# A change to a kernel

A Trainium2 kernel in raw Bass. Each change is traced through the code before it is run; then its result is given, and at the end why.

## The inputs

From the reference program:

~~~python
D_MODEL = 1024
BATCH = 1
SEQ = 256
DEPTH = 1
MIX_WIDTH = D_MODEL
CONV_CH = MIX_WIDTH // 2
RWKV_CH = MIX_WIDTH - CONV_CH
RWKV_HEAD = 64
RWKV_HEADS = RWKV_CH // RWKV_HEAD
CONV_WIDTH = 31
LORA_W = 64
LORA_A = 64
LORA_G = 128
RWKV_PROJ = 3 * RWKV_CH + LORA_W + LORA_A + LORA_G
IN_PROJ = 2 * CONV_CH + RWKV_PROJ
RWKV_SPLITS = [RWKV_CH, 2 * RWKV_CH, 3 * RWKV_CH, 3 * RWKV_CH + LORA_W, 3 * RWKV_CH + LORA_W + LORA_A]
PEER_HEADS = 8
PEER_NKEYS = 128
PEER_EXPERTS = PEER_NKEYS * PEER_NKEYS
PEER_DQ = 256
PEER_TOPK = 16
PEER_CHUNK = 128
RMS_EPS = 1e-6
LN_EPS = 1e-5
GN_EPS = 64e-5
F32 = jnp.float32
HEAD_DIM = 128
DSA_HEADS = 4
MOBA_HEADS = 4
IDX_HEADS = 8
IDX_DIM = 64
DSA_TOPK_MAX = 256
MOBA_BLOCK = 256
MOBA_TOPK = 3
D_FF = -(-8 * D_MODEL // 768) * 256
ROPE_THETA = 10000.0
EPS = 1e-6
NEG = -1e30
DSA_Q_BLOCK = 128
MOBA_Q_BLOCK = 32
DSA_W = DSA_HEADS * HEAD_DIM
MOBA_W = MOBA_HEADS * HEAD_DIM
IN_W = sum(IN_SIZES)
N_MOD = 6
def setup_inputs(seed=0):
    out = dict(first_inputs(seed))
    for name, value in second_inputs(seed + 1).items():
        if name != "x":
            out[name + "_2"] = value
    return out
def setup_inputs(seed=0):
    import zlib
    import numpy as np
    out = dict(_drawn_inputs(seed))
    spreads = {}
    factors = {'norm_mix_g': 4.509,
     'conv_dw_b': 5.268,
     'conv_ln_w': 6.759,
     'conv_ln_b': 6.914,
     'rwkv_w2': 2.905,
     'rwkv_a0': 4.147,
     'rwkv_k_k': 3.416,
     'rwkv_k_a': 3.591,
     'rwkv_gn_w': 7.424,
     'rwkv_gn_b': 7.369,
     'norm_ffn_g': 8.0,
     'g_mix_norm_2': 5.077,
     'g_ffn_norm_2': 4.07,
     'g_q_dsa_2': 8.0,
     'g_k_dsa_2': 8.0,
     'g_q_moba_2': 8.0,
     'g_k_moba_2': 8.0}
    for name, (base, spread) in spreads.items():
        noise = np.random.default_rng([zlib.crc32(name.encode()), seed]).standard_normal(out[name].shape)
        drawn = base * np.exp(spread * noise) if base else spread * noise
        out[name] = __import__('jax').numpy.asarray(drawn.astype(out[name].dtype))
    for name, factor in factors.items():
        out[name] = (out[name] * factor).astype(out[name].dtype)
    return out
~~~

## The kernel

This version passes the check below. Parts that the changes do not touch are left out, as marked.

~~~python
from contextlib import ExitStack
import numpy as np
import concourse.bass as bass
from concourse import mybir
ALU = mybir.AluOpType
ACT = mybir.ActivationFunctionType
F32 = mybir.dt.float32
U32 = mybir.dt.uint32
F32R = mybir.dt.float32r
AX_X = mybir.AxisListType.X
P = 128
D = 1024
KT = D // P
T = 256
TT = T // P
CH = 512
# ... lines 17 to 19 left out
C = 64
NC = T // C
HEADS, NKEYS, TOPK = 8, 128, 16
NSEL = HEADS * TOPK
DSA_TOPK = 64
FF = 2816
FT = FF // P
HD = 128
# ... lines 28 to 30 left out
RING = 4
SLOT = KT * 512
# ... lines 33 to 48 left out
    _n += _w
NCONST = _n
SLOTS = {}
# ... lines 52 to 58 stand in the diff
def shape_constants():
    c = np.zeros((P, NCONST), np.float32)
    def put(name, a):
# ... lines 62 to 78 left out
    rope = np.zeros((P, SLOT), np.float32)
    for n, dim in enumerate((HD, 64)):
# ... lines 81 to 83 left out
        rope[:, n * 512:n * 512 + T] = np.tile(np.cos(ang), (reps, 1))
        rope[:, n * 512 + T:n * 512 + 512] = np.tile(np.sin(ang), (reps, 1))
# ... lines 86 to 95 left out
def build(nc, xT_in, vecs_in, consts_in, slots_in, experts_in, out):
    with ExitStack() as ctx:
        def sb(name, shape, dt=F32):
            return ctx.enter_context(nc.sbuf_tensor(name, shape, dt))
        def sem(name):
            return ctx.enter_context(nc.semaphore(name))
        psum = [ctx.enter_context(nc.psum_tensor(f"bank{i}", [P, 512], F32)) for i in range(8)]
        ring_at = -(-nc.sbuf_base // 32) * 32
        ring = sb("ring", [P, RING, SLOT])
        xT = sb("xT", [P, KT, T])
        uT = sb("uT", [P, KT, T])
# ... lines 107 to 109 left out
        mod1 = sb("mod1", [P, 48])
        mod2 = sb("mod2", [P, 48])
        gain = sb("gain", [P, 4, KT])
        csil = sb("csil", [P, 2, KT])
        rstd = sb("rstd", [P, T])
        epsc = sb("epsc", [P, 4])
# ... lines 116 to 133 left out
        def vcol(name, j=0, n=1):
            return vec[:, VCOL[name] + j:VCOL[name] + j + n]
        ident, ones, bones = cst("ident"), cst("ones"), cst("bones")
        slot_loaded = [sem(f"slot_loaded{i}") for i in range(RING)]
        slot_used = [sem(f"slot_used{i}") for i in range(RING)]
        def slot(n, width=512, kts=KT, rounded=False):
            return (ring_r if rounded else ring)[:, n % RING, 0:kts * width].rearrange("p (k n) -> p k n", k=kts)
        def wait_slot(eng, n):
            eng.wait_ge(slot_loaded[n % RING], 16 * (n // RING + 1))
        def free_slot(ins, n):
            ins.then_inc(slot_used[n % RING], 1)
        def load_slots(eng, first, last):
            for n in range(first, min(last, NSLOTS)):
                if n >= RING:
                    eng.wait_ge(slot_used[n % RING], n // RING)
                eng.dma_start(ring[:, n % RING, :], slots_in[n]).then_inc(slot_loaded[n % RING], 16)
        def after(name, part=None):
            o, w = SLOTS[name]
            return o + (w if part is None else part) + RING
# ... lines 153 to 161 left out
        seq_v, seq_a, seq_g = sem("seq_v"), sem("seq_a"), sem("seq_g")
        chains = {}
        def chain(key, eng, s):
            if key not in chains:
                chains[key] = Chain(eng, s)
            chains[key].eng = eng
            return chains[key]
# ... lines 169 to 201 left out
        with nc.Block() as block:
            @block.sync
            def _(sp):
                sp.dma_start(vec[:], vecs_in).then_inc(in_ready, 16)
                load_slots(sp, 0, 2)
                sp.dma_start(con[:], consts_in).then_inc(in_ready, 16)
                sp.dma_start(xT[:], xT_in).then_inc(in_ready, 16)
                load_slots(sp, 2, after("ada"))
            @block.scalar
            def _(act):
                act.wait_ge(in_ready, 48)
                act.activation(csil[:, 0, :], vcol("c", 0, 8), ACT.Silu).then_inc(c_ready, 1)
                act.activation(csil[:, 1, :], vcol("c_2", 0, 8), ACT.Silu).then_inc(c_ready, 1)
                for q in range(4):
                    act_mod_row(act, q)
            @block.tensor
            def _(pe):
                pe.wait_ge(c_ready, 2)
                pe_mod(pe, 0, 4)
            @block.vector
            def _(dve):
                v = chain("v", dve, seq_v)
                for j, e in enumerate((RMS_EPS, LN_EPS, GN_EPS, 1.0)):
                    v(dve.memset(epsc[:, j:j + 1], e))
                dve.wait_ge(in_ready, 48)
                dve.wait_ge(gv_col, 4)
                v(dve.tensor_tensor(mod1[:, 0:16], psum[7][:, 0:16], vcol("ada_b", 0, 16), ALU.add))
# ... lines 229 to 263 stand in the diff
        xs = area(3598, NPROJ, T)
        ypad = area(7182, CT, TAPS - 1 + T)
        split_hi, split_lo, split_xhi, split_xlo = (sem("split_" + x) for x in ("hi", "lo", "xhi", "xlo"))
        class Split:
# ... lines 268 to 281 left out
            def weights(self, i, rounded=False):
                n, width, col, _ = self.pieces[i]
# ... lines 284 to 292 left out
            def act_hi(self, act, i):
                if i < len(self.pieces):
                    wait_slot(act, self.pieces[i][0])
                    if i >= self.buffers:
                        act.wait_ge(self.mm, self.pieces[i - self.buffers][3] + 1)
                    act.copy(self.hi[:, i % self.buffers], self.weights(i)).then_inc(split_hi, 1)
# ... lines 299 to 324 left out
        LEAD = 3
# ... lines 326 to 328 left out
        mean, var = area(9984, T), area(10240, T)
        cv_acc, cv_sq, cv_mm, cv_sd, cv_out = (sem(f"cv_{x}") for x in ("acc", "sq", "mm", "sd", "out"))
# ... lines 331 to 333 left out
        with nc.Block() as block:
            @block.sync
            def _(sp):
                load_slots(sp, after("ada"), after("ada2"))
            @block.gpsimd
            def _(pool):
                pool.memset(pB[:, :, 0:1], 0.0).then_inc(in_zero, 1)
                pool.memset(ypad[:, :, 0:TAPS - 1], 0.0).then_inc(in_zero, 1)
            @block.tensor
            def _(pe):
                for i, (s, col) in enumerate(w_in_tiles):
                    if i >= 5:
                        pe.wait_ge(in_ev, i - 4)
                    dst = psum[i % 5][:, 0:T]
# ... lines 348 to 366 left out
            def _(act):
                s0 = SLOTS["w_in"][0]
                win.act_start(act)
                for i in range(22):
                    win.act_hi(act, i + LEAD)
                    act.wait_ge(in_mm, i + 1)
                    src = psum[i % 5][:, 0:T]
                    if i % 4 == 3 or i == 21:
                        act.sem_inc(slot_used[(s0 + i // 4) % RING], 1)
# ... lines 376 to 379 left out
                    else:
                        ins = act.copy(pB[:, i - 8, 1:], src)
                    ins.then_inc(in_ev, 1)
                for q in (4, 5):
                    act_mod_row(act, q)
# ... lines 385 to 391 stand in the diff
            def _(dve):
                v = chain("v", dve, seq_v)
                win.dve_start(dve)
                for i in range(LEAD, SPLIT):
# ... lines 396 to 400 left out
                for j in range(TAPS):
                    for ct in range(CT):
                        n = j * CT + ct
                        src, wc = ypad[:, ct, j:j + T], vcol("conv_dw_w", n)
# ... lines 405 to 412 left out
                dve.wait_ge(cv_mm, 1)
                v(dve.tensor_scalar(mean, psum[0][:, 0:T], 1.0 / CH, None, ALU.mult))
# ... lines 415 to 422 stand in the diff
                                               ALU.mult, ALU.mult))
                    dve.tensor_scalar(mixT[:, ct, :], mixT[:, ct, :], vcol("conv_ln_b", ct), None,
                                      ALU.add).then_inc(cv_out, 1)
# ... lines 426 to 432 left out
        bv = area(B0 + 14336, CT, T)
# ... lines 434 to 436 left out
        T2, T3, T4 = uT[:, 0:4, :], uT[:, 4:8, :], mixT[:, 4:8, :]
        th = area(B0 + 18448, T)
        sg = area(B0 + 18704, T)
        assert B0 + 18960 <= ARENA
# ... lines 441 to 447 stand in the diff
                load_slots(sp, after("ada2"), after("ada3"))
            @block.gpsimd
            def _(pool):
                g = chain("g", pool, seq_g)
                for b in (BDk, BDb, BDc, BDr, BDv):
                    g(pool.memset(b[0:64, :, :, 1, :], 0.0))
                    g(pool.memset(b[64:128, :, :, 0, :], 0.0))
                pool.memset(dec[:, :, :, 0:1], 1.0).then_inc(rw["zero"], 1)
                pool.wait_ge(rw["xs"], NPROJ)
                for hh in range(2):
                    s = slice(64 * hh, 64 * hh + 64)
                    g(pool.tensor_copy(BDv[s, :, :, hh, :], by_chunk(xs[s, 8:12, :])))
            @block.vector
            def _(dve):
                v = chain("v", dve, seq_v)
                for i in (12, 13, *range(12)):
                    dve.scalar_tensor_tensor(xs[:, i, :], xs[:, i, :], vcol("rwkv_mu", i), pB[:, i, 1:T + 1],
                                             ALU.mult, ALU.add).then_inc(rw["xs"], 1)
# ... lines 466 to 470 left out
                dve.tensor_tensor(bv, T4, T4, ALU.mult).then_inc(rw["sq"], 1)
                dve.wait_ge(rw["sigw"], CT)
                v(dve.tensor_scalar(T2, T0, -float(np.exp(np.float64(-0.5))), None, ALU.mult))
                for ct in range(CT):
                    dve.tensor_tensor_scan(T3[:, ct, :], cst("chunk"), T2[:, ct, :], 0.0, ALU.mult,
                                           ALU.add).then_inc(rw["L"], 1)
                dve.wait_ge(rw["a"], CT)
                dve.wait_ge(rw["L"], CT)
                for ct in range(CT):
                    v(dve.tensor_scalar(T0[:, ct, :], T1[:, ct, :], -1.0, vcol("rwkv_k_a", ct), ALU.add, ALU.mult))
                v(dve.scalar_tensor_tensor(T0, T0, 1.0, k, ALU.add, ALU.mult))
# ... lines 482 to 490 stand in the diff
                dve.wait_ge(rw["zero"], 1)
                for ct in range(CT):
                    dve.tensor_tensor(RH[:, ct, :, 0, :], by_chunk(T4)[:, ct], dec[:, ct, :, 0:C], ALU.mult).then_inc(rw["kap"], 1)
                    dve.tensor_tensor(RH[:, ct, :, 1, :], by_chunk(r)[:, ct], dec[:, ct, :, 1:], ALU.mult).then_inc(rw["rs"], 1)
                dve.tensor_tensor(bS.rearrange("p a b c -> p a (b c)"), T1, T3, ALU.mult).then_inc(rw["bs"], 1)
# ... lines 496 to 499 left out
                dve.wait_ge(rw["bonus"], 2)
# ... lines 501 to 504 left out
            def _(act):
                act.wait_ge(rw["xs"], 2)
                act.activation(th[0:64], xs[0:64, 12, :], ACT.Tanh).then_inc(rw["th"], 1)
                act.activation(sg, xs[:, 13, :], ACT.Sigmoid).then_inc(rw["sg"], 1)
                for ct in range(CT):
                    act.wait_ge(rw["lora"], ct // 2 + 1)
                    col = slice((ct % 2) * T, (ct % 2 + 1) * T)
                    act.activation(T0[:, ct, :], psum[ct // 2][:, col], ACT.Sigmoid,
                                   bias=vcol("rwkv_w0", ct)).then_inc(rw["sigw"], 1)
                    act.activation(T1[:, ct, :], psum[2 + ct // 2][:, col], ACT.Sigmoid,
                                   bias=vcol("rwkv_a0", ct)).then_inc(rw["a"], 1)
                for h in range(2):
                    act.wait_ge(rw["g"], h + 1)
# ... lines 518 to 527 stand in the diff
                        act.wait_ge(rw["L"], ct + 1)
                        if sign < 0:
                            act.wait_ge(rw["D"], ct + 1)
                        act.activation(dec[:, ct, :, 1:] if sign > 0 else by_chunk(T3)[:, ct], by_chunk(T3)[:, ct],
                                       ACT.Exp, scale=float(sign)).then_inc(rw["D"], 1)
                act_mod_row(act, 7)
                act_mod_row(act, 8)
                act.wait_ge(rw["kap"], CT)
                act.wait_ge(rw["rs"], CT)
                act.wait_ge(rw["bs"], 1)
# ... lines 538 to 602 left out
        sq = area(512, NC, CT, C)
        rc_mm, rc_ev, rc_zero, rc_half, rc_sum, rc_var, rc_sd = (sem(f"rc_{x}") for x in ("mm", "ev", "zero", "half", "sum", "var", "sd"))
        def two(bank, n=P):
# ... lines 606 to 615 left out
        with nc.Block() as block:
            @block.gpsimd
            def _(pool):
                g = chain("g", pool, seq_g)
                for n in names:
                    if n not in ("tb", "tk"):
                        g(pool.memset(mat[n][0:64, :, C:P], 0.0))
                        g(pool.memset(mat[n][64:128, :, 0:C], 0.0))
                for a in (RP[0][:, :, 0, :], WM[0][:, :, 0, :], RP[1][:, :, 1, :], WM[1][:, :, 1, :]):
                    g(pool.memset(a[0:64, :, C:P], 0.0))
                    g(pool.memset(a[64:128, :, 0:C], 0.0))
                g(pool.memset(Ybd, 0.0))
                pool.memset(Ss, 0.0).then_inc(rc_zero, 1)
# ... lines 629 to 692 left out
            def _(dve):
# ... lines 694 to 697 left out
                for c in range(NC):
# ... lines 699 to 702 left out
                    def tiles(h):
# ... lines 704 to 708 left out
                    def last(ins):
                        ins.then_inc(rc_ev, 1)
                    def copy(k, dst):
                        for h in HALVES:
                            last(dve.tensor_copy(dst[:, tiles(h)], two(begin(k, h))))
# ... lines 714 to 780 left out
                mu, vr, sd = (st[:, i].rearrange("p n c -> p (n c)") for i in range(3))
# ... lines 782 to 807 left out
                v(dve.scalar_tensor_tensor(gain[:, 1, :], mod1[:, 32:40], 1.0, vcol("norm_ffn_g", 0, 8), ALU.add, ALU.mult))
            @block.scalar
            def _(act):
                act.wait_ge(rc_var, 1)
# ... lines 812 to 818 stand in the diff
                        x_split)
            with nc.Block() as block:
                @block.sync
                def _(sp):
                    load_slots(sp, *load)
                @block.tensor
# ... lines 825 to 837 stand in the diff
                    if not x_split:
                        sp3.dve_x(dve)
                    for i in range(1, LEAD):
                        sp3.dve_lo(dve, i)
                    for i, (s, _) in enumerate(tiles):
                        sp3.dve_lo(dve, i + LEAD)
                        dve.wait_ge(mm, i + 1)
                        dve.scalar_tensor_tensor(xT[:, i, :], psum[i][:, 0:T], gates[:, i:i + 1], xT[:, i, :],
                                                 ALU.mult, ALU.add).then_inc(ev, 1)
                        if i == len(tiles) - 1 or tiles[i + 1][0] != s:
                            dve.sem_inc(slot_used[(s0 + s) % RING], 1)
        eight = [(i // 4, (i % 4) * P) for i in range(8)]
# ... lines 850 to 856 stand in the diff
        wq_mm, wq_ev, ut_mm = sem("wq_mm"), sem("wq_ev"), sem("ut_mm")
        wq = Split([(SLOTS["w_q"][0] + i // 4, 512, (i % 4) * P, i) for i in range(NHP)], KT, uT, 6144, wq_mm)
        with nc.Block() as block:
            @block.sync
            def _(sp):
                load_slots(sp, after("w_out"), after("w_q"))
            @block.tensor
            def _(pe):
                for tt in range(TT):
                    for h in range(2):
                        for j in range(4):
                            ins = pe.transpose(psum[4 + 2 * tt + h][:, j * P:(j + 1) * P],
                                               uT[:, 4 * h + j, tt * P:(tt + 1) * P], ident)
                        ins.then_inc(ut_mm, 1)
                for i in range(NHP):
                    if i >= 4:
                        pe.wait_ge(wq_ev, i - 3)
                    wq.pe_products(pe, i, psum[i % 4][:, 0:T]).then_inc(wq_mm, 1)
            @block.vector
            def _(dve):
                wq.dve_start(dve)
                for i in range(LEAD, NHP):
                    wq.dve_lo(dve, i)
# ... lines 880 to 913 left out
            def _(sp):
                load_slots(sp, after("w_q"), after("mod2"))
# ... lines 916 to 1010 left out
        ptok = area(6144, TT, D)
        assert ROWS_AT + GRING * 2 * D <= ARENA and ROWS_AT >= 6144 + TT * D
        pe_copied = sem("pe_copied")
# ... lines 1014 to 1020 stand in the diff
                dve.tensor_copy(prob2, prob.rearrange("p t h k -> p t (h k)"))
                dve.tensor_copy(expert2, expert)
        LOOPS = NSEL // BODY
        with nc.Block() as block:
            @block.gpsimd
            def _(pool):
                for tt in range(TT):
                    with pool.Fori(0, LOOPS) as i:
                        for half in range(2):
# ... lines 1030 to 1034 left out
                            pool.sem_inc(turn, 1)
# ... lines 1036 to 1065 left out
            def _(act):
                for tt in range(TT):
                    with act.Fori(0, LOOPS) as i:
                        for q in range(BODY):
                            act.wait_ge(dotted, i * BODY + (tt * NSEL + q + 1))
                            act.activation(hgel[:, q:q + 1], hdot[:, q:q + 1], ACT.Gelu).then_inc(gelued, 1)
            @block.tensor
            def _(pe):
# ... lines 1074 to 1076 left out
                pe.sem_inc(rows_used, GRING)
# ... lines 1078 to 1086 left out
        with nc.Block() as block:
            @block.scalar
            def _(act):
# ... lines 1090 to 1095 stand in the diff
                for b in range(4):
                    for kk in range(2):
                        for tt in range(TT):
                            k = 2 * b + kk
# ... lines 1100 to 1119 stand in the diff
        sgate = area(7424, 2 * KT, T)
        wi = area(11520, TT, HEADS)
        IDX_SCALE = (8 ** -0.5) * (64 ** -0.5)
        full = slice(0, P)
        def item(kind, s, col, dst, func=ACT.Copy, scale=1.0):
            return kind, s, col, dst, func, scale
        items = [item("feat", 0, i * P, qk[:, i, :]) for i in range(4)]
        items += [item("feat", 1, i * P, qk[:, 4 + i, :]) for i in range(4)]
        items += [item("token", 2, tt, vtok[:, 0, tt, :]) for tt in range(TT)]
        items += [item("feat", 3, i * P, qki[:, i, :]) for i in range(4)]
        items += [item("key", 4, 0, qki[:, 4, :])]
        items += [item("weight", 4, tt, wi[:, tt, :], scale=IDX_SCALE) for tt in range(TT)]
# ... lines 1132 to 1138 stand in the diff
        with nc.Block() as block:
            @block.sync
            def _(sp):
                load_slots(sp, after("mod2"), after("w_in2"))
            @block.tensor
            def _(pe):
                s0 = SLOTS["w_in2"][0]
                for n, (kind, s, col, *_) in enumerate(items):
# ... lines 1147 to 1150 left out
                    bank, w = psum[n % 8], slot(s0 + s)
                    if kind == "feat":
                        wi2.pe_products(pe, i2_feat.index(n), bank[:, 0:T]).then_inc(i2_mm, 1)
# ... lines 1154 to 1165 left out
            def _(act):
                s0 = SLOTS["w_in2"][0]
                wi2.act_start(act)
                for n, (kind, s, col, dst, func, scale) in enumerate(items):
                    if kind == "feat":
                        wi2.act_hi(act, i2_feat.index(n) + LEAD)
                    act.wait_ge(i2_mm, n + 1)
                    if n == len(items) - 1 or items[n + 1][1] != s:
                        act.sem_inc(slot_used[(s0 + s) % RING], 1)
                    width = {"feat": T, "key": T, "token": CH, "weight": HEADS}[kind]
                    act.activation(dst, psum[n % 8][:, 0:width], func, scale=scale).then_inc(i2_ev, 1)
            @block.vector
            def _(dve):
                wi2.dve_start(dve)
                for i in range(LEAD, len(i2_feat)):
                    wi2.dve_lo(dve, i)
        if STOP == "w_in2":
            return
        rope = slot(SLOTS["rope"][0], P, 32).rearrange("p k n -> p (k n)")
        cos, sin = (rope[:, 0:T], rope[:, 512:512 + T]), (rope[:, T:512], rope[:, 512 + T:1024])
        causal = rope[:, 1024:1536].rearrange("p (t s) -> p t s", t=TT)
        rot = (rope[:, 1536:1664], rope[:, 1664:1792])
        rs = area(11552, 16, T)
        ro = area(15648, 4, 2, T)
# ... lines 1190 to 1205 stand in the diff
                    for j in range(2):
                        if g < 3:
                            if 2 * g + j == 5:
                                continue
                            l, r = rot[1], qki[:, 2 * g + j, :]
                        elif g < 11:
                            l, r = ones, rs[:, 2 * (g - 3) + j, :]
                        else:
# ... lines 1214 to 1227 stand in the diff
                v = chain("v", dve, seq_v)
                def rotate(g, x, n, which, base):
# ... lines 1230 to 1236 stand in the diff
                    dve.tensor_tensor(x, x, t, ALU.add).then_inc(hr["fin"], 1)
                for g in range(3):
# ... lines 1239 to 1246 stand in the diff
                for i in range(8):
                    rotate(11 + i, qk[:, 2 * i:2 * i + 2, :], 2, 0, "rev")
        if STOP == "rope":
            return
        relu = area(0 + 15648, 4, T)
# ... lines 1252 to 1255 left out
        ix_mm, ix_relu, ix_acc, ix_top = sem("ix_mm"), sem("ix_relu"), sem("ix_acc"), sem("ix_top")
        width = [P * (tt + 1) for tt in range(TT)]
        with nc.Block() as block:
            @block.tensor
            def _(pe):
# ... lines 1261 to 1270 stand in the diff
                    tt = n // HEADS
# ... lines 1272 to 1279 stand in the diff
                    tt, h = n // HEADS, n % HEADS
                    dve.wait_ge(ix_relu, n + 1)
                    if h:
                        dve.wait_ge(ix_acc, n)
                    dst = score[:, tt, 0:width[tt]]
                    prev = causal[:, tt, 0:width[tt]] if h == 0 else dst
                    dve.scalar_tensor_tensor(dst, relu[:, n % 4, 0:width[tt]], wi[:, tt, h:h + 1], prev,
                                             ALU.mult, ALU.add).then_inc(ix_acc, 1)
                dve.wait_ge(ix_acc, TT * HEADS)
                count = 0
                for r in range(DSA_TOPK // 8):
                    for op in range(2):
                        for tt in range(TT):
                            src = score if r == 0 else left
# ... lines 1294 to 1314 left out
        at = {x: sem("at_" + x) for x in ("s", "sm", "max", "exp", "rec", "p", "t", "pT", "o", "oT")}
        def what(n):
            b, h, tt = n // 8, n // 2 % 4, n % 2
            return b, h, tt, width[tt]
# ... lines 1319 to 1325 stand in the diff
                    b, h, tt, w = what(n)
                    if n >= 4:
                        pe.wait_ge(at["sm"], n - 3)
                    pe.matmul(psum[n % 4][:, 0:w], qk[:, 8 * b + h, tt * P:(tt + 1) * P], qk[:, 8 * b + 4 + h, 0:w],
                              start=True, stop=True).then_inc(at["s"], 1)
                def flips(n):
                    b, h, tt, w = what(n)
                    pe.wait_ge(at["p"], n + 1)
                    if n >= 2:
                        pe.wait_ge(at["pT"], n - 1)
# ... lines 1336 to 1338 left out
                    ins.then_inc(at["t"], 1)
                def values(n):
                    b, h, tt, w = what(n)
                    pe.wait_ge(at["pT"], n + 1)
# ... lines 1343 to 1376 left out
                dve.sem_inc(slot_used[SLOTS["rope"][0] % RING], 1)
            @block.scalar
            def _(act):
                for n in range(NI + 3):
# ... lines 1381 to 1385 left out
                    if 2 <= n < NI + 2:
                        m, w = n - 2, what(n - 2)[3]
                        act.wait_ge(at["t"], m + 1)
                        if m >= 2:
                            act.wait_ge(at["o"], m - 1)
                        act.copy(pT[:, m % 2, 0:w], psum[4 + m % 2][:, 0:w]).then_inc(at["pT"], 1)
                    if n >= 3:
                        b, h, tt, w = what(n - 3)
                        act.wait_ge(at["o"], n - 2)
                        act.copy(mixT[:, 4 * b + h, tt * P:(tt + 1) * P], psum[6 + (n - 3) % 2][:, 0:P]).then_inc(at["oT"], 1)
# ... lines 1396 to 1398 left out
        gated = area(17696, 4, T)
        br_mm, br_ev, br_t = sem("br_mm"), sem("br_ev"), sem("br_t")
        wbr = Split([(SLOTS["w_br"][0] + n // 8, D, (n % 8) * P, n) for n in range(16)], 4, mixT, 19840, br_mm)
# ... lines 1402 to 1408 stand in the diff
                    if n >= 8:
                        pe.wait_ge(br_ev, n - 7)
                    wbr.pe_products(pe, n, psum[n % 8][:, 0:T], 4 * (n // 8)).then_inc(br_mm, 1)
            @block.scalar
            def _(act):
                wbr.act_start(act)
                for n in range(LEAD, 16):
                    wbr.act_hi(act, n)
            @block.vector
            def _(dve):
                s0 = SLOTS["w_br"][0]
                wbr.dve_start(dve)
                for n in range(16):
# ... lines 1422 to 1424 left out
                    if m == 7:
                        dve.sem_inc(slot_used[(s0 + b) % RING], 1)
                    dst = gated[:, m % 4, :] if b else merged[:, m, :]
                    if b and m >= 4:
                        dve.wait_ge(br_t, m - 3)
                    dve.tensor_tensor(dst, psum[n % 8][:, 0:T], sgate[:, n, :], ALU.mult).then_inc(br_ev, 1)
                    if b:
                        dve.wait_ge(br_ev, n + 1)
                        dve.tensor_tensor(merged[:, m, :], merged[:, m, :], dst, ALU.add).then_inc(br_t, 1)
# ... lines 1434 to 1440 stand in the diff
        wgu = Split([(SLOTS["w_gu"][0] + n // 4, 512, (n % 4) * P, n) for n in range(4 * NGU)], KT, uT, 5632, gu_mm)
        ffh, ffl = area(15872, FT, T, rounded=True), area(21504, FT, T, rounded=True)
        ff_hi = sem("ff_hi")
        with nc.Block() as block:
            @block.sync
            def _(sp):
                load_slots(sp, after("w_out2"), after("w_gu"))
            @block.tensor
            def _(pe):
                for n in range(4 * NGU):
                    s, j = n // 4, n % 4
                    if s >= 2:
                        if j < 2:
                            pe.wait_ge(gu_act, 2 * (s - 2) + j + 1)
                        else:
                            pe.wait_ge(gu_ev, 2 * (s - 2) + j - 1)
                    wgu.pe_products(pe, n, psum[n % 8][:, 0:T]).then_inc(gu_mm, 1)
# ... lines 1458 to 1474 left out
            def _(dve):
                wgu.dve_start(dve)
                for m in range(4 * NGU):
                    s, j = m // 4, m % 4
                    wgu.dve_lo(dve, m + LEAD)
                    if j >= 2:
# ... lines 1481 to 1484 left out
                        if j == 3:
                            dve.sem_inc(slot_used[(SLOTS["w_gu"][0] + s) % RING], 1)
                    elif s >= 2:
                        n = 2 * (s - 2) + j
                        dve.wait_ge(ff_hi, n + 1)
                        dve.tensor_tensor(ffl[:, n, :], ff[:, n, :], ffh[:, n, :], ALU.subtract)
                for n in range(FT - 4, FT):
# ... lines 1492 to 1498 stand in the diff
            def _(sp):
                sp.dma_start(out, xT[:]).then_inc(out_done, 16)
                sp.wait_ge(out_done, 16)
STOP = None
def kernel(**inputs):
# ... lines 1504 to 1510 left out
    def tiles(n, a):
        k = a.shape[0] // P
        slots[n, :, 0:k * a.shape[1]] = a.reshape(k, P, -1).transpose(1, 0, 2).reshape(P, -1)
    def fill(name, a, width=512):
        s0, n = SLOTS[name]
        for s in range(n):
            tiles(s0 + s, a[:, s * width:(s + 1) * width])
# ... lines 1518 to 1521 left out
    wi = w["w_in"][0][:, 2560:]
# ... lines 1523 to 1530 left out
    slots[SLOTS["keys"][0], :, 0:2048] = w["peer_sub_keys"][0].reshape(16, NKEYS, P).transpose(2, 0, 1).reshape(P, -1)
    wi = w["w_in_2"][0]
    s = SLOTS["w_in2"][0]
# ... lines 1534 to 1541 stand in the diff
    tiles(SLOTS["w_br"][0] + 1, w["w_br_moba_2"][0])
    fill("w_out2", w["w_out_2"][0])
    gu = w["w_gate_up_2"][0]
    for j in range(11):
        tiles(SLOTS["w_gu"][0] + j, np.concatenate([gu[:, j * 256:(j + 1) * 256],
                                                    gu[:, FF + j * 256:FF + (j + 1) * 256]], axis=1))
    fill("w_down", w["w_down_2"][0], P)
    experts = np.concatenate([w["peer_u"][0], w["peer_v"][0]], axis=1)
    xT = np.ascontiguousarray(w["x"][0].T.reshape(KT, P, T).transpose(1, 0, 2))
# ... lines 1551 to 1559 left out
~~~

## The check

Each version is built for the chip and then run in the instruction-level simulator with its race detector on. The run must end, and the outputs must be finite and agree with the reference within bounds. A version can fail by a data race, a semaphore race, a deadlock, NaN or inf, wrong values, a read of memory that it has not written, or a refusal by the build. The simulator fills memory that was never written with NaN and refuses most reads of bytes that still belong to an earlier tile.

## Change 1, to the kernel above

~~~diff
--- before.py
+++ after.py
@@ -52,7 +52,7 @@
 _n = 0
 for _name, _w in [("ada", 4), ("w_in", 6), ("ada2", 2), ("lora", 1), ("ada3", 6), ("w_out", 2), ("w_q", 4),
                   ("keys", 1), ("mod2", 12),
-                  ("w_in2", 12), ("rope", 1), ("w_br", 2), ("w_out2", 2), ("w_gu", 11), ("w_down", 8)]:
+                  ("w_in2", 10), ("rope", 1), ("gates", 2), ("w_br", 2), ("w_out2", 2), ("w_gu", 11), ("w_down", 8)]:
     SLOTS[_name] = (_n, _w)
     _n += _w
 NSLOTS = _n
@@ -229,35 +229,52 @@
                 v(dve.scalar_tensor_tensor(gain[:, 0, :], mod1[:, 8:16], 1.0, vcol("norm_mix_g", 0, 8), ALU.add, ALU.mult))
         if STOP == "mod":
             return
-        def norm_block(tag, gains, shifts, dst, then_load=None):
-            sq_ready, ms_ready, sd_ready, n_ready = (sem(f"{tag}_{x}") for x in ("sq", "ms", "sd", "n"))
-            sq = dst
+        nm_sq, nm_ms, nm_rstd, nm_n = (sem("nm_" + x) for x in ("sq", "ms", "rstd", "n"))
+        norms = [0]
+        def inverse_root(act, dst, src, scale, eps, s, value):
+            act.activation(dst, src, ACT.Ln, bias=eps, scale=scale).then_inc(s, 1)
+            act.wait_ge(s, value)
+            return act.activation(dst, dst, ACT.Exp, scale=-0.5)
+        def act_squares(act, ready):
+            for k in range(KT):
+                ready(k)
+                act.activation(uT[:, k, :], xT[:, k, :], ACT.Square).then_inc(nm_sq, 1)
+        def pe_sum_squares(pe):
+            for k in range(KT):
+                pe.wait_ge(nm_sq, KT * norms[0] + k + 1)
+                ins = pe.matmul(psum[0][:, 0:T], ones, uT[:, k, :], start=(k == 0), stop=(k == KT - 1))
+            ins.then_inc(nm_ms, 1)
+        def norm_block(gains, shifts, dst, fresh=False, then=False):
             with nc.Block() as block:
                 @block.scalar
                 def _(act):
-                    act.activation(sq[:, :, :], xT[:, :, :], ACT.Square).then_inc(sq_ready, 1)
-                    act.wait_ge(ms_ready, 1)
-                    act.activation(rstd[:], psum[0][:, 0:T], ACT.Sqrt, bias=epsc[:, 0:1],
-                                   scale=1.0 / D).then_inc(sd_ready, 1)
+                    if fresh:
+                        act_squares(act, lambda k: None)
+                    act.wait_ge(nm_ms, norms[0] + 1)
+                    inverse_root(act, rstd[:], psum[0][:, 0:T], 1.0 / D, epsc[:, 0:1], nm_rstd,
+                                 2 * norms[0] + 1).then_inc(nm_rstd, 1)
+                    if shifts is not None:
+                        for k in range(KT):
+                            act.wait_ge(nm_n, KT * norms[0] + k + 1)
+                            act.activation(dst[:, k, :], dst[:, k, :], ACT.Identity, bias=shifts[:, k:k + 1])
+                    if then:
+                        act_squares(act, lambda k: act.wait_ge(nm_n, KT * norms[0] + k + 1))
                 @block.tensor
                 def _(pe):
-                    pe.wait_ge(sq_ready, 1)
-                    for k in range(KT):
-                        ins = pe.matmul(psum[0][:, 0:T], ones, sq[:, k, :], start=(k == 0), stop=(k == KT - 1))
-                    ins.then_inc(ms_ready, 1)
+                    if fresh:
+                        pe_sum_squares(pe)
+                    if then:
+                        norms[0] += 1
+                        pe_sum_squares(pe)
+                        norms[0] -= 1
                 @block.vector
                 def _(dve):
-                    v = chain("v", dve, seq_v)
-                    dve.wait_ge(sd_ready, 1)
-                    v(dve.reciprocal(rstd[:], rstd[:]))
+                    dve.wait_ge(nm_rstd, 2 * norms[0] + 2)
                     for k in range(KT):
-                        ins = dve.scalar_tensor_tensor(dst[:, k, :], xT[:, k, :], gains[:, k:k + 1], rstd[:],
-                                                       ALU.mult, ALU.mult).then_inc(n_ready, 1)
-                    if shifts is not None:
-                        for k in range(KT):
-                            dve.wait_ge(n_ready, k + 1)
-                            dve.tensor_scalar(dst[:, k, :], dst[:, k, :], shifts[:, k:k + 1], None, ALU.add)
-        norm_block("mix", gain[:, 0, :], mod1[:, 0:8], uT)
+                        dve.scalar_tensor_tensor(dst[:, k, :], xT[:, k, :], gains[:, k:k + 1], rstd[:],
+                                                 ALU.mult, ALU.mult).then_inc(nm_n, 1)
+            norms[0] += 1
+        norm_block(gain[:, 0, :], mod1[:, 0:8], uT, fresh=True)
         if STOP == "norm1":
             return
         pB = area(0, NPROJ, T + 1)
@@ -385,7 +402,7 @@
                 act.wait_ge(cv_acc, TAPS * CT + CT)
                 act.activation(sqc, mixT[:, 0:CT, :], ACT.Square).then_inc(cv_sq, 1)
                 act.wait_ge(cv_mm, 2)
-                act.activation(var, psum[1][:, 0:T], ACT.Sqrt, bias=epsc[:, 1:2], scale=1.0 / CH).then_inc(cv_sd, 1)
+                inverse_root(act, var, psum[1][:, 0:T], 1.0 / CH, epsc[:, 1:2], cv_sd, 1).then_inc(cv_sd, 1)
                 act.wait_ge(cv_out, CT)
                 act.activation(mixT[:, 0:CT, :], mixT[:, 0:CT, :], ACT.Silu).then_inc(seq_a, 1)
             @block.vector
@@ -415,8 +432,7 @@
                 for ct in range(CT):
                     dve.tensor_tensor(mixT[:, ct, :], mixT[:, ct, :], mean, ALU.subtract).then_inc(cv_acc, 1)
                 dve.tensor_tensor(xs, pB[:, :, 0:T], pB[:, :, 1:T + 1], ALU.subtract)
-                dve.wait_ge(cv_sd, 1)
-                v(dve.reciprocal(var, var))
+                dve.wait_ge(cv_sd, 2)
                 for ct in range(CT):
                     dve.wait_ge(cv_acc, TAPS * CT + ct + 1)
                     v(dve.scalar_tensor_tensor(mixT[:, ct, :], mixT[:, ct, :], vcol("conv_ln_w", ct), var,
@@ -441,7 +457,7 @@
         def by_chunk(a):
             return a.rearrange("p c (n t) -> p c n t", n=NC)
         rw = {x: sem("rw_" + x) for x in ("zero", "xs", "th", "sg", "lora", "sigw", "a", "g", "ld", "L", "D", "sq",
-                                          "ss", "nrm", "kap", "bs", "ks", "rs", "rk", "bonus", "gout")}
+                                          "ss", "nrm", "kap", "bs", "ks", "rs", "rk", "bonus", "gout", "ssmax")}
         with nc.Block() as block:
             @block.sync
             def _(sp):
@@ -482,9 +498,12 @@
                 for ct in range(CT):
                     v(dve.tensor_scalar(T2[:, ct, :], r[:, ct, :], vcol("rwkv_r_k", ct), None, ALU.mult))
                 dve.tensor_tensor(T2, T2, T0, ALU.mult).then_inc(rw["rk"], 1)
+                for h in range(2):
+                    dve.wait_ge(rw["ss"], h + 1)
+                    v(dve.tensor_scalar(bv[:, 2 * h:2 * h + 2, :], psum[1 + h][:, :].rearrange("p (c t) -> p c t", c=2),
+                                        1e-24, None, ALU.max))
+                dve.sem_inc(rw["ssmax"], 1)
                 dve.wait_ge(rw["nrm"], 2)
-                v(dve.tensor_scalar(bv, bv, 1e-12, None, ALU.max))
-                v(dve.reciprocal(bv, bv))
                 v(dve.tensor_tensor(T4, T4, bv, ALU.mult))
                 v(dve.tensor_tensor(T1, T1, T4, ALU.mult))
                 dve.wait_ge(rw["D"], 2 * CT)
@@ -518,10 +537,10 @@
                     act.copy(gate[:, 2 * h:2 * h + 2, :], psum[4 - 4 * h][:, :].rearrange("p (c t) -> p c t", c=2)
                              ).then_inc(rw["gout"], 1)
                 act_mod_row(act, 6)
-                for h in range(2):
-                    act.wait_ge(rw["ss"], h + 1)
-                    act.activation(bv[:, 2 * h:2 * h + 2, :], psum[1 + h][:, :].rearrange("p (c t) -> p c t", c=2),
-                                   ACT.Sqrt).then_inc(rw["nrm"], 1)
+                act.wait_ge(rw["ssmax"], 1)
+                act.activation(bv, bv, ACT.Ln).then_inc(rw["nrm"], 1)
+                act.wait_ge(rw["nrm"], 1)
+                act.activation(bv, bv, ACT.Exp, scale=-0.5).then_inc(rw["nrm"], 1)
                 act.wait_ge(rw["zero"], 1)
                 for sign in (1, -1):
                     for ct in range(CT):
@@ -812,7 +831,8 @@
                 act.activation(st[:, 2], st[:, 1], ACT.Sqrt).then_inc(rc_sd, 1)
         if STOP == "rwkv":
             return
-        def residual_block(tag, name, tiles, rhs, gates, load, at, width=512, kts=KT, buffers=6, x_split=None):
+        def residual_block(tag, name, tiles, rhs, gates, load, at, width=512, kts=KT, buffers=6, x_split=None,
+                           squares=True):
             mm, ev = sem(tag + "_mm"), sem(tag + "_ev")
             s0 = SLOTS[name][0]
             sp3 = Split([(s0 + s, width, col, i) for i, (s, col) in enumerate(tiles)], kts, rhs, at, mm, buffers,
@@ -825,13 +845,20 @@
                 def _(pe):
                     for i in range(len(tiles)):
                         sp3.pe_products(pe, i, psum[i][:, 0:T], wait_x=not x_split).then_inc(mm, 1)
+                    if squares:
+                        pe_sum_squares(pe)
                 @block.scalar
                 def _(act):
                     sp3.act_hi(act, 0)
                     if not x_split:
                         sp3.act_x(act)
-                    for i in range(1, len(tiles)):
+                    for i in range(1, LEAD):
                         sp3.act_hi(act, i)
+                    for i in range(len(tiles)):
+                        sp3.act_hi(act, i + LEAD)
+                        if squares:
+                            act.wait_ge(ev, i + 1)
+                            act.activation(uT[:, i, :], xT[:, i, :], ACT.Square).then_inc(nm_sq, 1)
                 @block.vector
                 def _(dve):
                     sp3.dve_lo(dve, 0)
@@ -850,7 +877,7 @@
         residual_block("o1", "w_out", eight, mixT, mod1[:, 16:24], (after("ada3"), after("w_out")), 0)
         if STOP == "w_out":
             return
-        norm_block("ffn", gain[:, 1, :], mod1[:, 24:32], uT)
+        norm_block(gain[:, 1, :], mod1[:, 24:32], uT)
         NHP = 2 * HEADS
         qT = area(0, NHP, T)
         utok = area(4096, TT, D)
@@ -1014,7 +1041,7 @@
         row_loaded = [sem(f"row_loaded{j}") for j in range(GRING)]
         staged, pstaged, rows_used, dotted, gelued, diag_ready, z_ready, turn = (
             sem(x) for x in ("staged", "pstaged", "rows_used", "dotted", "gelued", "diag_ready", "z_ready", "turn"))
-        px_ev, px_mm = sem("px_ev"), sem("px_mm")
+        px_ev, px_mm, px_out = sem("px_ev"), sem("px_mm"), sem("px_out")
         with nc.Block() as block:
             @block.vector
             def _(dve):
@@ -1090,6 +1117,7 @@
                 for tt in range(TT):
                     for h in range(2):
                         act.copy(ptok[:, tt, 512 * h:512 * h + 512], psum[2 * tt + h][:, :]).then_inc(px_ev, 1)
+                act_squares(act, lambda k: act.wait_ge(px_out, k + 1))
             @block.tensor
             def _(pe):
                 pe.wait_ge(px_ev, 2 * TT)
@@ -1100,20 +1128,17 @@
                             ins = pe.transpose(psum[4 + b][:, kk * T + tt * P:kk * T + (tt + 1) * P],
                                                ptok[:, tt, k * P:(k + 1) * P], ident)
                     ins.then_inc(px_mm, 1)
+                pe_sum_squares(pe)
             @block.vector
             def _(dve):
                 for k in range(KT):
                     dve.wait_ge(px_mm, k // 2 + 1)
                     dve.scalar_tensor_tensor(xT[:, k, :], psum[4 + k // 2][:, (k % 2) * T:(k % 2 + 1) * T],
-                                             mod1[:, 40 + k:41 + k], xT[:, k, :], ALU.mult, ALU.add)
+                                             mod1[:, 40 + k:41 + k], xT[:, k, :], ALU.mult, ALU.add).then_inc(px_out, 1)
         if STOP == "peer":
             return
-        norm_block("fin", vcol("final_g", 0, 8), None, uT)
-        with nc.Block() as block:
-            @block.scalar
-            def _(act):
-                act.copy(xT[:, :, :], uT[:, :, :])
-        norm_block("mix2", gain[:, 2, :], mod2[:, 0:8], uT)
+        norm_block(vcol("final_g", 0, 8), None, xT, then=True)
+        norm_block(gain[:, 2, :], mod2[:, 0:8], uT)
         qk = area(0, 16, T)
         qki = area(4096, 5, T)
         vtok = area(5376, 2, TT, CH)
@@ -1132,7 +1157,7 @@
         items += [item("feat", 5, i * P, qk[:, 8 + i, :]) for i in range(4)]
         items += [item("feat", 6, i * P, qk[:, 12 + i, :]) for i in range(4)]
         items += [item("token", 7, tt, vtok[:, 1, tt, :]) for tt in range(TT)]
-        items += [item("feat", 8 + i // 4, (i % 4) * P, sgate[:, i, :], ACT.Sigmoid) for i in range(16)]
+        items += [item("feat", 8 + i // 4, (i % 4) * P, sgate[:, i, :], ACT.Sigmoid) for i in range(8)]
         i2_mm, i2_ev = sem("i2_mm"), sem("i2_ev")
         i2_feat = [n for n, it in enumerate(items) if it[0] == "feat"]
         wi2 = Split([(SLOTS["w_in2"][0] + items[n][1], 512, items[n][2], n) for n in i2_feat], KT, uT, 11552, i2_mm)
@@ -1190,16 +1215,34 @@
         GROUPS = 19
         hr = {x: sem("hr_" + x) for x in ("sq", "mm", "iev", "sev", "rec", "nrm", "cs", "rev", "fin")}
         gains2 = ("g_q_dsa_2", "g_k_dsa_2", "g_q_moba_2", "g_k_moba_2")
+        gt_mm, gt_ev = sem("gt_mm"), sem("gt_ev")
+        def pe_gate(pe, n):
+            wait_slot(pe, SLOTS["gates"][0] + n // 4)
+            if n >= 4:
+                pe.wait_ge(gt_ev, n - 3)
+            for k in range(KT):
+                ins = pe.matmul(psum[4 + n % 4][:, 0:T], slot(SLOTS["gates"][0] + n // 4)[:, k, (n % 4) * P:(n % 4 + 1) * P],
+                                uT[:, k, :], start=(k == 0), stop=(k == KT - 1))
+            ins.then_inc(gt_mm, 1)
+        def act_gates(act, first, last):
+            for n in range(first, last):
+                act.wait_ge(gt_mm, n + 1)
+                if n % 4 == 3:
+                    act.sem_inc(slot_used[(SLOTS["gates"][0] + n // 4) % RING], 1)
+                act.activation(sgate[:, 8 + n, :], psum[4 + n % 4][:, 0:T], ACT.Sigmoid).then_inc(gt_ev, 1)
         with nc.Block() as block:
             @block.tensor
             def _(pe):
                 wait_slot(pe, SLOTS["rope"][0])
                 for g in range(GROUPS):
-                    bank = psum[g % 8]
-                    if 8 <= g < 11:
-                        pe.wait_ge(hr["iev"], g - 7)
+                    bank = psum[g % 4]
+                    if 4 <= g < 7:
+                        pe.wait_ge(hr["iev"], g - 3)
+                    elif 7 <= g < 15:
+                        pe.wait_ge(hr["sev"], g - 6)
+                    elif g >= 15:
+                        pe.wait_ge(hr["rev"], g - 14)
                     if g >= 11:
-                        pe.wait_ge(hr["sev"], g - 10)
                         pe.wait_ge(hr["nrm"], 2 * (g - 11) + 2)
                     if 3 <= g < 11:
                         pe.wait_ge(hr["sq"], (g - 3) // 2 + 1)
@@ -1214,14 +1257,21 @@
                             l, r = rot[0], qk[:, 2 * (g - 11) + j, :]
                         ins = pe.matmul(bank[:, j * T:(j + 1) * T], l, r, start=True, stop=True)
                     ins.then_inc(hr["mm"], 1)
+                    if g in (2, 10, 12, 14):
+                        pe_gate(pe, (2, 10, 12, 14).index(g))
             @block.scalar
             def _(act):
                 for i in range(4):
                     act.activation(rs[:, 4 * i:4 * i + 4, :], qk[:, 4 * i:4 * i + 4, :], ACT.Square).then_inc(hr["sq"], 1)
                 for g in range(3, 11):
                     act.wait_ge(hr["mm"], g + 1)
-                    act.activation(rs[:, 2 * g - 6:2 * g - 4, :], psum[g % 8][:, :].rearrange("p (j t) -> p j t", j=2),
-                                   ACT.Sqrt, bias=epsc[:, 0:1], scale=1.0 / HD).then_inc(hr["sev"], 1)
+                    act.activation(rs[:, 2 * g - 6:2 * g - 4, :], psum[g % 4][:, :].rearrange("p (j t) -> p j t", j=2),
+                                   ACT.Ln, bias=epsc[:, 0:1], scale=1.0 / HD).then_inc(hr["sev"], 1)
+                for i in range(8):
+                    act.wait_ge(hr["sev"], i + 1)
+                    act.activation(rs[:, 2 * i:2 * i + 2, :], rs[:, 2 * i:2 * i + 2, :], ACT.Exp,
+                                   scale=-0.5).then_inc(hr["rec"], 1)
+                act_gates(act, 0, 4)
             @block.vector
             def _(dve):
                 wait_slot(dve, SLOTS["rope"][0])
@@ -1230,7 +1280,7 @@
                     dve.wait_ge(hr["mm"], g + 1)
                     t = ro[:, g % 4, 0:n, :]
                     s = [P, n, T]
-                    ps = psum[g % 8][:, 0:n * T].rearrange("p (j t) -> p j t", j=n)
+                    ps = psum[g % 4][:, 0:n * T].rearrange("p (j t) -> p j t", j=n)
                     v(dve.tensor_tensor(t, ps, sin[which].unsqueeze(1).to_broadcast(s), ALU.mult))
                     dve.sem_inc(hr[base], 1)
                     v(dve.tensor_tensor(x, x, cos[which].unsqueeze(1).to_broadcast(s), ALU.mult))
@@ -1239,8 +1289,7 @@
                     n = 1 if g == 2 else 2
                     rotate(g, qki[:, 2 * g:2 * g + n, :], n, 1, "iev")
                 for i in range(8):
-                    dve.wait_ge(hr["sev"], i + 1)
-                    v(dve.reciprocal(rs[:, 2 * i:2 * i + 2, :], rs[:, 2 * i:2 * i + 2, :]))
+                    dve.wait_ge(hr["rec"], i + 1)
                     for j in (2 * i, 2 * i + 1):
                         dve.scalar_tensor_tensor(qk[:, j, :], qk[:, j, :], vcol(gains2[j // 4]), rs[:, j, :],
                                                  ALU.mult, ALU.mult).then_inc(hr["nrm"], 1)
@@ -1261,10 +1310,12 @@
                 for n in range(TT * HEADS):
                     tt, h = n // HEADS, n % HEADS
                     s = slice(64 * (h % 2), 64 * (h % 2) + 64)
-                    if n >= 8:
-                        pe.wait_ge(ix_relu, n - 7)
-                    pe.matmul(psum[n % 8][:, 0:width[tt]], qki[s, h // 2, tt * P:(tt + 1) * P],
+                    if n >= 4:
+                        pe.wait_ge(ix_relu, n - 3)
+                    pe.matmul(psum[n % 4][:, 0:width[tt]], qki[s, h // 2, tt * P:(tt + 1) * P],
                               qki[s, 4, 0:width[tt]], start=True, stop=True).then_inc(ix_mm, 1)
+                for n in range(4, 8):
+                    pe_gate(pe, n)
             @block.scalar
             def _(act):
                 for n in range(TT * HEADS):
@@ -1272,8 +1323,9 @@
                     act.wait_ge(ix_mm, n + 1)
                     if n >= 4:
                         act.wait_ge(ix_acc, n - 3)
-                    act.activation(relu[:, n % 4, 0:width[tt]], psum[n % 8][:, 0:width[tt]],
+                    act.activation(relu[:, n % 4, 0:width[tt]], psum[n % 4][:, 0:width[tt]],
                                    ACT.Relu).then_inc(ix_relu, 1)
+                act_gates(act, 4, 8)
             @block.vector
             def _(dve):
                 for n in range(TT * HEADS):
@@ -1319,7 +1371,7 @@
         with nc.Block() as block:
             @block.sync
             def _(sp):
-                load_slots(sp, after("w_in2"), after("rope"))
+                load_slots(sp, after("w_in2"), after("gates"))
             @block.tensor
             def _(pe):
                 def scores(n):
@@ -1402,7 +1454,7 @@
         with nc.Block() as block:
             @block.sync
             def _(sp):
-                load_slots(sp, after("rope"), after("w_br"))
+                load_slots(sp, after("gates"), after("w_br"))
             @block.tensor
             def _(pe):
                 for n in range(16):
@@ -1434,7 +1486,7 @@
         if STOP == "merged":
             return
         residual_block("o2", "w_out2", eight, merged, mod2[:, 16:24], (after("w_br"), after("w_out2")), 0)
-        norm_block("ffn2", gain[:, 3, :], mod2[:, 24:32], uT)
+        norm_block(gain[:, 3, :], mod2[:, 24:32], uT)
         ff = area(0, FT, T)
         gu_mm, gu_act, gu_ev = sem("gu_mm"), sem("gu_act"), sem("gu_ev")
         NGU = SLOTS["w_gu"][1]
@@ -1492,7 +1544,7 @@
                     dve.wait_ge(ff_hi, n + 1)
                     dve.tensor_tensor(ffl[:, n, :], ff[:, n, :], ffh[:, n, :], ALU.subtract)
         residual_block("dn", "w_down", [(i, 0) for i in range(8)], ff, mod2[:, 40:48],
-                       (after("w_gu"), NSLOTS), 0, width=P, kts=FT, buffers=4, x_split=(ffh, ffl))
+                       (after("w_gu"), NSLOTS), 0, width=P, kts=FT, buffers=4, x_split=(ffh, ffl), squares=False)
         out_done = sem("out_done")
         with nc.Block() as block:
             @block.sync
@@ -1534,8 +1586,9 @@
     for j in range(4):
         tiles(s + j, wi[:, j * 512:(j + 1) * 512])
     tiles(s + 4, np.concatenate([wi[:, 2048:2120], np.zeros((D, 440), np.float32)], axis=1))
-    for j in range(7):
+    for j in range(5):
         tiles(s + 5 + j, wi[:, 2120 + j * 512:2120 + (j + 1) * 512])
+    fill("gates", wi[:, 2120 + 5 * 512:])
     consts, rope = shape_constants()
     slots[SLOTS["rope"][0]] = rope
     tiles(SLOTS["w_br"][0], w["w_br_dsa_2"][0])
~~~

### Trace

1. Hunks in order.
- SLOTS: `w_in2` 12→10, new `gates` 2 after `rope`.
- `norm_block`: shared `nm_sq/nm_ms/nm_rstd/nm_n`, counter `norms[0]`; squares into uT, sum in psum[0], Ln and Exp for rstd, shift on ScalarE.
- Conv: `var` by `inverse_root`, `cv_sd` now reaches 2.
- RWKV: VectorE reads psum[1], psum[2] into `bv`; new `ssmax`; `nrm` reused.
- `residual_block`: squares into uT, sum in psum[0], act loop reordered.
- PEER end: `px_out`, squares and sum. The copy block is gone; the final norm writes xT.
- Rope and index blocks: banks mod 4, gate matmuls in banks 4 to 7, `gt_mm/gt_ev`.
- Loads renamed around `gates`; host slots refilled.

2. Slots. Does the renumbering starve or misplace a load? Let w_in2 start at W (0 below). Rope is 10, gates 11 and 12, w_br 13 and 14; the total 10+1+2 equals the old 12+1, so NSLOTS holds. The w_in2 block loads up to exclusive `after("w_in2")` = 14, so 10..13 load there, needing uses of 6..9, all freed by the items loop (the last item has s=9). Attention loads 14..16: 14 needs rope, freed by `dve.sem_inc(slot_used[SLOTS["rope"][0] % RING], 1)`; 15 and 16 need gates, freed at n=3 and n=7 after `gt_mm`. The w_br block loads 17 and 18, needing 13 and 14. Every slot gets one release.

3. Host data. Do the columns match? Old tiles covered 2120+7*512 = 5704. Now j=0..4 covers to 4680, and `fill("gates", wi[:, 2120 + 5 * 512:])` takes 4680..5703, 1024 columns, two slots. Items 0..7 of sgate use slots 8 and 9; `sgate[:, 8 + n, :]` covers the rest. Consistent.

4. Norm counters, by hand. Each sum adds 8 to nm_sq and 1 to nm_ms.
- Norm 0 (fresh): waits nm_sq 1..8; nm_ms 1; nm_rstd 1, then 2; dve waits 2; nm_n 1..8.
- o1 with norms=1: waits 9..16; nm_ms 2. Norm 1 waits nm_ms 2, nm_rstd 3 and 4, nm_n 9..16.
- PEER end with norms=2: 17..24; nm_ms 3. The final norm waits 3, nm_rstd 5 and 6, nm_n 17..24. Its `then` sum raises norms to 3: waits 25..32, nm_ms 4, and restores 2 before the increment.
- Norm 3 waits nm_ms 4, nm_rstd 7 and 8, nm_n base 24.
- o2 with norms=4: 33..40, nm_ms 5; norm 4 waits 5.
All match.

5. Norm hazards. Can dve overwrite uT while PE sums it? dve waits nm_rstd, which follows act's `nm_ms` wait, and that increment sits on the last matmul. The Trainium skill's PSUM page says matmul-attached increments fire on completion and matmuls complete in order. The Ln-to-Exp read on one engine is guarded by `act.wait_ge(s, value)`. The shift on dst waits nm_n per k. In the final norm, act reads xT[:, k] only after nm_n 16+k+1, and psum[0] is rewritten only after nm_sq 25, behind act's Ln in the chain Ln, Exp, nm_rstd, dve, nm_n. The removed copy block only moved uT into xT, which dst=xT now does directly.

6. Conv. `inverse_root(..., cv_sd, 1).then_inc(cv_sd, 1)` gives 2; dve waits 2. The reciprocal is gone and `var` now holds the inverse root directly. Closed.

7. RWKV. Does dve read psum before PE is done, or does a cycle appear? dve waits ss h+1, after its own `rk` increment; ss depends on `sq`, issued earlier on dve. `sem_inc(ssmax)` runs on the sequencer; is the max complete by then? It is wrapped in `v(...)`. `Chain` is left out, but `rotate` in the unchanged code uses `v(...)` followed by `dve.sem_inc(hr[base], 1)` to hand PSUM back, and dependent reads after `v` carry no other wait, so `v` waits for its instruction. Act then runs Ln (nrm 1), waits, Exp (nrm 2); dve waits nrm 2. max(ss,1e-24) followed by the inverse root equals 1/max(sqrt(ss),1e-12); 1e-24 is a normal fp32. The PE lines are left out; both nrm values now come after both psum reads, so a PE wait on nrm would only be stronger.

8. Residual. Does act waiting on `ev` stall its own producers? At i, act_hi(i+3) precedes the wait for ev i+1; dve does dve_lo(i+3), then waits mm i+1, which needs hi i and lo i, already issued. With buffers 6, act_hi(i+3) needs mm i-2; in dn with buffers 4, mm i. Indices past the end fall to `if i < len(self.pieces)`. psum[0] for the sum starts after nm_sq, behind ev 1, so dve's read of bank 0 is over. For o2, uT was last read by the gates two blocks earlier. The line for `merged` is left out; 15648 to 17696 is exactly 2048 wide before `gated`, so nothing points at uT.

9. PEER end. PE has waited px_ev 4 before any transpose, so act's reads of banks 0..3 are finished before psum[0] is written. `px_out` k+1 orders each xT column before its square.

10. Rope banks. g=4,5,6 reuse banks 0,1,2 of g=0,1,2: iev 1,2,3. g=7 reuses bank 3 of g=3: sev 1; g=14 reuses g=10: sev 8. g=15 reuses g=11: rev 1; g=18: rev 4. All readers are covered, and act and dve use g%4 too. Gates 0..3 write banks 4..7, untouched here by the others. Progress: act's Ln needs mm through g=10; PE gets there with iev and sev only. g=11 needs nrm 2, from rec 1, from Exp after all Ln. Gates at g=2,10,12,14 wait only for a loaded slot, so nothing circles. Act overwrites rs[2g-6] only after mm g+1, so the square has been consumed.

11. Index block. n=4 waits relu 1, n=15 waits 12: the prior user of the bank each time. Gates 4..7 wait gt_ev 1..4, met already. Who holds uT here? The mix norm wrote it and no printed line rewrites it until o2; placements of `score` and `left` are left out. sgate 7424..11520 stays clear of rs at 11552. New operands are fp32 in SBUF, with PSUM destinations one bank each; GpSimd gets no PSUM operand.

12. Weighing. No fault was found. Semaphores drop (four shared ones replace four per norm). Ln followed by Exp carries small relative error, harmless unless a top-k tie is near. The riskiest new access is the late gate read of uT with banks 4..7; it closes by `pe.wait_ge(gt_ev, n - 3)` and the unchanged uT. The forecast is a pass, with hidden placements as the remaining doubt.

Verdict before the run: it passes the check (chance of passing: 82 in 100).

### Result

The version passed the check.

## Why change 1 passed

A near version deadlocked:

~~~text
DeadlockException: Deadlock detected!
simulate(): machine quiescent with 5 timeline(s) still parked — deadlock:
  Core 0: PL waits for ACT, ACT waits for PL.
  The program has branches, so an instruction said to be still to come may never run.
  Core 0: PL is stuck at I-7344 (EventSemaphore): barrier_Pool_Activation_PE_DVE_SP_gather (Sem96) is 3 and must be >= 4. ACT I-7595 (Drain, just before kernel.py:1439) would add 1, but comes 36 instructions after I-7336, where ACT is stuck; 32 more instructions would add to it.
[cut]
~~~

From that version to this one:

~~~diff
--- before.py
+++ after.py
@@ -1232,7 +1232,4 @@
                 act.activation(sgate[:, 8 + n, :], psum[4 + n % 4][:, 0:T], ACT.Sigmoid).then_inc(gt_ev, 1)
         with nc.Block() as block:
-            @block.sync
-            def _(sp):
-                load_slots(sp, after("w_in2"), after("rope"))
             @block.tensor
             def _(pe):
@@ -1375,5 +1372,5 @@
             @block.sync
             def _(sp):
-                load_slots(sp, after("rope"), after("gates"))
+                load_slots(sp, after("w_in2"), after("gates"))
             @block.tensor
             def _(pe):
~~~

The easiest place to break was where the ring load after `w_in2` is issued. Counting from w_in2 = 0, `rope` is slot 10, `gates` are slots 11 and 12, and `after("w_in2")` is 14. Loading slot 14 first needs slot 10 released: `eng.wait_ge(slot_used[n % RING], n // RING)`. The only printed release of rope is `dve.sem_inc(slot_used[SLOTS["rope"][0] % RING], 1)`, in the attention block. In this version SP issues `load_slots(sp, after("w_in2"), after("gates"))` in that same block, so DVE can release rope while SP waits. Slots 15 and 16 need the gates slots, already released by `act_gates`.

The near version put `load_slots(sp, after("w_in2"), after("rope"))`, which is slot 14 alone, in the rope block, two blocks before the release. No engine passes a block's end until all arrive. The message shows Pool's gather at 3 of 4. The likely missing party is SP; its entry is cut. ACT at I-7336 likely already waits for Pool's answer, and I-7595 is its contribution to a later barrier. Only the two load hunks differ, which ties the hang to them.

The rule comes from the code: a ring wait must be met by a release that does not lie behind the waiting block's own barrier. The simulator pass settles nothing about the chip.

The trace in hindsight. The forecast was right. Step 2 decided it: "14 needs rope, freed by" the DVE `sem_inc`, with the load placed in attention, the very point on which the near version hung. It did not spell out that the release must not lie in a later block than the load.

Step 10 is false in "PE gets there with iev and sev only": for g from 3 to 10 PE also waits `hr["sq"]`, values 1 to 4. Those come from act's first four squares, so its conclusion stands. Step 8 is false in "two blocks earlier": the last gate products that read uT stand in the index block, and the attention and `w_br` blocks lie between it and o2, so it is at least three blocks earlier. Its conclusion stands too. The other counts recompute.

Steps 7, 8 and 11 leaned on left-out lines: `Chain`, the placement of `merged`, and of `score` and `left`. The pass settles these doubts for the simulated run.

To carry over. When ring slots are inserted or a load is moved between blocks, find for each loaded slot the release of the slot RING earlier, and check that it is not placed in a later block than the load, behind the barrier the loading engine must reach.
